# Filler matmuls on the tensor engine at the norm, modulation and sample-attention waits

A Trainium2 kernel in raw Bass, reviewed for correctness before it was run.

## The reference

~~~python
import math
import jax, jax.numpy as jnp
from jax import lax
import numpy as np
D_MODEL = 1024
BATCH = 1
SEQ = 512
DEPTH = 2
DEC_BATCH = 8
DEC_SEQ = 4
PAST_LEN = 1024
PAGE_SIZE = 128
N_BRANCH = 4
D_BR = D_MODEL // N_BRANCH
HEAD_DIM = 64
N_HEADS = D_BR // HEAD_DIM
CONV_W = 3
POOL_WINDOWS = (2, 4, 8, 16)
POOL_GROUP = D_BR // len(POOL_WINDOWS)
POOL_CTX = max(POOL_WINDOWS) - 1
RANK_W = D_MODEL // 16
RANK_A = D_MODEL // 16
RANK_G = D_MODEL // 8
D_CONV_IN = 3 * D_BR
D_RWKV_IN = 3 * D_BR + RANK_W + RANK_A + RANK_G
D_POOL_IN = D_BR
D_SB_IN = 3 * D_BR
D_IN = D_CONV_IN + D_RWKV_IN + D_POOL_IN + D_SB_IN
IN_SPLITS = (D_CONV_IN, D_CONV_IN + D_RWKV_IN, D_CONV_IN + D_RWKV_IN + D_POOL_IN)
RWKV_SPLITS = (D_BR, 2 * D_BR, 3 * D_BR, 3 * D_BR + RANK_W, 3 * D_BR + RANK_W + RANK_A)
D_FF = ((8 * D_MODEL // 3 + 127) // 128) * 128
N_MOD = 9
SB_BLOCK = 128
SB_BIAS_INIT = -8.0
EPS = 1e-6
LNX_EPS = 64e-5
kernel_name = 'hybrid_conv_rwkv7_pool_stickbreak_step'
def rmsnorm(x, g):
    xf = x.astype(jnp.float32)
    y = xf * lax.rsqrt(jnp.mean(xf * xf, axis=-1, keepdims=True) + EPS)
    return (y * g.astype(jnp.float32)).astype(x.dtype)
def heads(t):
    return t.reshape(t.shape[:-1] + (N_HEADS, HEAD_DIM)).astype(jnp.float32)
def swiglu(u, w_up, w_down):
    h = u @ w_up
    a, b = jnp.split(h, 2, axis=-1)
    return (jax.nn.silu(a) * b) @ w_down
def short_conv_mixer(p, conv_prev, conv_w):
    b_gate, c_gate, xv = jnp.split(p, 3, axis=-1)
    z = c_gate * xv
    z_ext = jnp.concatenate([conv_prev.astype(z.dtype), z], axis=1)
    T = z.shape[1]
    y = conv_w[0] * z_ext[:, 0:T]
    for i in range(1, CONV_W):
        y = y + conv_w[i] * z_ext[:, i:i + T]
    return b_gate * y, z_ext[:, -(CONV_W - 1):]
def rwkv7_mixer(p, shift_prev, wkv_prev, mu, w0, w_w2, a0, w_a2, w_g2, k_k, k_a, r_k, lnx_g, lnx_b):
    B, T, _ = p.shape
    p_prev = jnp.concatenate([shift_prev[:, None, :].astype(p.dtype), p[:, :-1]], axis=1)
    xs = p + (p_prev - p) * mu
    r, k, v, wd, ad, gd = jnp.split(xs, RWKV_SPLITS, axis=-1)
    w_log = -jax.nn.softplus(-(w0 + jnp.tanh(wd) @ w_w2)) - 0.5
    decay = jnp.exp(-jnp.exp(w_log.astype(jnp.float32)))
    a = jax.nn.sigmoid(a0 + ad @ w_a2)
    g = jax.nn.sigmoid(gd) @ w_g2
    kk = heads(k * k_k)
    kk = kk / jnp.maximum(jnp.sqrt(jnp.sum(kk * kk, axis=-1, keepdims=True)), 1e-12)
    k = k * (1.0 + (a - 1.0) * k_a)
    r_h, w_h, k_h, v_h, a_h = heads(r), heads(decay), heads(k), heads(v), heads(a)
    def step(S, inp):
        r_t, w_t, k_t, v_t, kk_t, a_t = inp
        sa = jnp.einsum('bhij,bhj->bhi', S, -kk_t)
        S = (S * w_t[:, :, None, :] + sa[..., None] * (kk_t * a_t)[:, :, None, :]
             + v_t[..., None] * k_t[:, :, None, :])
        return S, jnp.einsum('bhij,bhj->bhi', S, r_t)
    seq = tuple(jnp.moveaxis(t, 1, 0) for t in (r_h, w_h, k_h, v_h, kk, a_h))
    S_last, y = lax.scan(step, wkv_prev.astype(jnp.float32), seq)
    y = jnp.moveaxis(y, 0, 1)
    mean = jnp.mean(y, axis=-1, keepdims=True)
    var = jnp.mean(jnp.square(y - mean), axis=-1, keepdims=True)
    y = (y - mean) * lax.rsqrt(var + LNX_EPS) * heads(lnx_g) + heads(lnx_b)
    bonus = jnp.sum(r_h * k_h * heads(r_k), axis=-1, keepdims=True) * v_h
    out = (y + bonus).reshape(B, T, D_BR).astype(p.dtype) * g
    return out, p[:, -1], S_last
def pool_mixer(p, pool_prev, pos0, w_pool, pool_scale):
    B, T, _ = p.shape
    z_ext = jnp.concatenate([pool_prev.astype(p.dtype), p], axis=1).astype(jnp.float32)
    cs = jnp.concatenate([jnp.zeros((B, 1, D_BR), jnp.float32), jnp.cumsum(z_ext, axis=1)], axis=1)
    pos = pos0 + jnp.arange(T)
    outs = []
    for gi, w in enumerate(POOL_WINDOWS):
        sl = slice(gi * POOL_GROUP, (gi + 1) * POOL_GROUP)
        s = cs[:, POOL_CTX + 1:POOL_CTX + 1 + T, sl] - cs[:, POOL_CTX + 1 - w:POOL_CTX + 1 - w + T, sl]
        cnt = jnp.minimum(w, pos + 1).astype(jnp.float32)[None, :, None]
        outs.append(s / cnt - z_ext[:, POOL_CTX:, sl])
    d = jnp.stack(outs, axis=2).astype(p.dtype)
    y = jnp.einsum('btgc,gcd->btgd', d, w_pool).reshape(B, T, D_BR) * pool_scale
    return y, z_ext[:, -POOL_CTX:].astype(p.dtype)
def stick_breaking(q, k, v, qpos, kpos, sb_bias):
    z = jnp.einsum('bqhd,bkhd->bhqk', q.astype(jnp.float32), k.astype(jnp.float32)) * (HEAD_DIM ** -0.5)
    z = z + sb_bias.astype(jnp.float32)[None, :, None, None]
    causal = kpos[None, :] < qpos[:, None]
    log_keep = jnp.where(causal, jax.nn.log_sigmoid(-z), 0.0)
    after = lax.cumsum(log_keep, axis=3, reverse=True) - log_keep
    A = jnp.where(causal, jnp.exp(jax.nn.log_sigmoid(z) + after), 0.0)
    return jnp.einsum('bhqk,bkhd->bqhd', A, v.astype(jnp.float32)).astype(v.dtype)
def sb_attention(q, k_all, v_all, pos0, sb_bias):
    B, T, H, d = q.shape
    kpos = jnp.arange(k_all.shape[1])
    qpos = pos0 + jnp.arange(T)
    blk = SB_BLOCK if T % SB_BLOCK == 0 else T
    nb = T // blk
    qb = jnp.moveaxis(q.reshape(B, nb, blk, H, d), 1, 0)
    pb = qpos.reshape(nb, blk)
    o = lax.map(lambda args: stick_breaking(args[0], k_all, v_all, args[1], kpos, sb_bias), (qb, pb))
    return jnp.moveaxis(o, 0, 1).reshape(B, T, H * d)
def trunk_layer(l, x, c, pos0, k_past, v_past, conv_prev, shift_prev, wkv_prev, pool_prev, P):
    B, T, D = x.shape
    mod = (jax.nn.silu(c) @ P['ada_w'][l] + P['ada_b'][l]).reshape(B, N_MOD, D)
    sh1, sc1, g1, sh2, sc2, g2, sh3, sc3, g3 = [mod[:, i][:, None, :] for i in range(N_MOD)]
    ng = P['norm_g'][l]
    u = rmsnorm(x, ng[0]) * (1.0 + sc1) + sh1
    x = x + 0.5 * g1 * swiglu(u, P['w_ffn_up'][l, 0], P['w_ffn_down'][l, 0])
    u = rmsnorm(x, ng[1]) * (1.0 + sc2) + sh2
    proj = u @ P['w_in'][l]
    p_conv, p_rwkv, p_pool, p_sb = jnp.split(proj, IN_SPLITS, axis=-1)
    y_a, conv_new = short_conv_mixer(p_conv, conv_prev, P['conv_w'][l])
    y_b, shift_new, wkv_new = rwkv7_mixer(
        p_rwkv, shift_prev, wkv_prev, P['rwkv_mu'][l], P['rwkv_w0'][l], P['rwkv_w2'][l],
        P['rwkv_a0'][l], P['rwkv_a2'][l], P['rwkv_g2'][l], P['rwkv_k_k'][l], P['rwkv_k_a'][l],
        P['rwkv_r_k'][l], P['rwkv_lnx_g'][l], P['rwkv_lnx_b'][l])
    y_c, pool_new = pool_mixer(p_pool, pool_prev, pos0, P['pool_w'][l], P['pool_scale'][l])
    q, k, v = jnp.split(p_sb, 3, axis=-1)
    q = rmsnorm(q.reshape(B, T, N_HEADS, HEAD_DIM), P['q_norm_g'][l])
    k = rmsnorm(k.reshape(B, T, N_HEADS, HEAD_DIM), P['k_norm_g'][l])
    v = v.reshape(B, T, N_HEADS, HEAD_DIM)
    k_all = jnp.concatenate([k_past.astype(k.dtype), k], axis=1)
    v_all = jnp.concatenate([v_past.astype(v.dtype), v], axis=1)
    y_d = sb_attention(q, k_all, v_all, pos0, P['sb_bias'][l])
    merged = jnp.zeros_like(x)
    for i, y_i in enumerate((y_a, y_b, y_c, y_d)):
        merged = merged + jax.nn.sigmoid(u @ P['w_gate'][l, i]) * (y_i @ P['w_branch'][l, i])
    x = x + g2 * (merged @ P['w_out'][l])
    u = rmsnorm(x, ng[2]) * (1.0 + sc3) + sh3
    x = x + 0.5 * g3 * swiglu(u, P['w_ffn_up'][l, 1], P['w_ffn_down'][l, 1])
    return x, (k, v, conv_new, shift_new, wkv_new, pool_new)
def setup_inputs(seed: int = 0) -> dict:
    key = jax.random.key(seed)
    keys = list(jax.random.split(key, 48))
    f32 = jnp.float32
    L = DEPTH
    def nrm(shape, scale):
        return jax.random.normal(keys.pop(), shape, f32) * scale
    def near(shape, base):
        return base + nrm(shape, 0.02)
    n_pages = PAST_LEN // PAGE_SIZE
    n_used = DEC_BATCH * n_pages
    n_phys = (n_used * 5 + 3) // 4
    page_table = jax.random.permutation(keys.pop(), n_phys)[:n_used].reshape(DEC_BATCH, n_pages).astype(jnp.int32)
    return {
        'x_prompt': nrm((BATCH, SEQ, D_MODEL), 1.0),
        'x_sample': nrm((DEC_BATCH, DEC_SEQ, D_MODEL), 1.0),
        'c_prompt': nrm((BATCH, D_MODEL), 1.0),
        'c_sample': nrm((DEC_BATCH, D_MODEL), 1.0),
        'cache_k': nrm((L, n_phys, PAGE_SIZE, N_HEADS, HEAD_DIM), 1.0),
        'cache_v': nrm((L, n_phys, PAGE_SIZE, N_HEADS, HEAD_DIM), 1.0),
        'page_table': page_table,
        'state_conv': nrm((L, DEC_BATCH, CONV_W - 1, D_BR), 0.5),
        'state_shift': nrm((L, DEC_BATCH, D_RWKV_IN), 0.5),
        'state_wkv': nrm((L, DEC_BATCH, N_HEADS, HEAD_DIM, HEAD_DIM), 0.5),
        'state_pool': nrm((L, DEC_BATCH, POOL_CTX, D_BR), 0.5),
        'ada_w': nrm((L, D_MODEL, N_MOD * D_MODEL), 0.5 * D_MODEL ** -0.5),
        'ada_b': nrm((L, N_MOD * D_MODEL), 0.02),
        'norm_g': near((L, 3, D_MODEL), 1.0),
        'w_ffn_up': nrm((L, 2, D_MODEL, 2 * D_FF), D_MODEL ** -0.5),
        'w_ffn_down': nrm((L, 2, D_FF, D_MODEL), D_FF ** -0.5),
        'w_in': nrm((L, D_MODEL, D_IN), D_MODEL ** -0.5),
        'conv_w': nrm((L, CONV_W, D_BR), CONV_W ** -0.5),
        'rwkv_mu': jax.random.uniform(keys.pop(), (L, D_RWKV_IN), f32),
        'rwkv_w0': nrm((L, D_BR), 1.0),
        'rwkv_w2': nrm((L, RANK_W, D_BR), 0.1 * RANK_W ** -0.5),
        'rwkv_a0': nrm((L, D_BR), 0.1),
        'rwkv_a2': nrm((L, RANK_A, D_BR), RANK_A ** -0.5),
        'rwkv_g2': nrm((L, RANK_G, D_BR), RANK_G ** -0.5),
        'rwkv_k_k': near((L, D_BR), 0.85),
        'rwkv_k_a': near((L, D_BR), 1.0),
        'rwkv_r_k': nrm((L, D_BR), 0.1),
        'rwkv_lnx_g': near((L, D_BR), 1.0),
        'rwkv_lnx_b': nrm((L, D_BR), 0.02),
        'pool_w': nrm((L, len(POOL_WINDOWS), POOL_GROUP, POOL_GROUP), POOL_GROUP ** -0.5),
        'pool_scale': near((L, D_BR), 1.0),
        'q_norm_g': near((L, HEAD_DIM), 1.0),
        'k_norm_g': near((L, HEAD_DIM), 1.0),
        'sb_bias': SB_BIAS_INIT + nrm((L, N_HEADS), 0.5),
        'w_gate': nrm((L, N_BRANCH, D_MODEL, D_MODEL), D_MODEL ** -0.5),
        'w_branch': nrm((L, N_BRANCH, D_BR, D_MODEL), D_BR ** -0.5),
        'w_out': nrm((L, D_MODEL, D_MODEL), D_MODEL ** -0.5),
    }
def reference(x_prompt, x_sample, c_prompt, c_sample, cache_k, cache_v, page_table,
              state_conv, state_shift, state_wkv, state_pool,
              ada_w, ada_b, norm_g, w_ffn_up, w_ffn_down, w_in, conv_w,
              rwkv_mu, rwkv_w0, rwkv_w2, rwkv_a0, rwkv_a2, rwkv_g2, rwkv_k_k, rwkv_k_a, rwkv_r_k,
              rwkv_lnx_g, rwkv_lnx_b, pool_w, pool_scale, q_norm_g, k_norm_g, sb_bias,
              w_gate, w_branch, w_out):
    P = {'ada_w': ada_w, 'ada_b': ada_b, 'norm_g': norm_g, 'w_ffn_up': w_ffn_up,
         'w_ffn_down': w_ffn_down, 'w_in': w_in, 'conv_w': conv_w, 'rwkv_mu': rwkv_mu,
         'rwkv_w0': rwkv_w0, 'rwkv_w2': rwkv_w2, 'rwkv_a0': rwkv_a0, 'rwkv_a2': rwkv_a2,
         'rwkv_g2': rwkv_g2, 'rwkv_k_k': rwkv_k_k, 'rwkv_k_a': rwkv_k_a, 'rwkv_r_k': rwkv_r_k,
         'rwkv_lnx_g': rwkv_lnx_g, 'rwkv_lnx_b': rwkv_lnx_b, 'pool_w': pool_w,
         'pool_scale': pool_scale, 'q_norm_g': q_norm_g, 'k_norm_g': k_norm_g, 'sb_bias': sb_bias,
         'w_gate': w_gate, 'w_branch': w_branch, 'w_out': w_out}
    bp = x_prompt.shape[0]
    bs = x_sample.shape[0]
    n_pages = page_table.shape[1]
    past_len = n_pages * PAGE_SIZE
    dt = x_prompt.dtype
    hp, hs = x_prompt, x_sample
    new_p = [[] for _ in range(6)]
    new_s = [[] for _ in range(6)]
    for l in range(DEPTH):
        hp, st_p = trunk_layer(
            l, hp, c_prompt, 0,
            jnp.zeros((bp, 0, N_HEADS, HEAD_DIM), dt), jnp.zeros((bp, 0, N_HEADS, HEAD_DIM), dt),
            jnp.zeros((bp, CONV_W - 1, D_BR), dt), jnp.zeros((bp, D_RWKV_IN), dt),
            jnp.zeros((bp, N_HEADS, HEAD_DIM, HEAD_DIM), jnp.float32),
            jnp.zeros((bp, POOL_CTX, D_BR), dt), P)
        k_past = cache_k[l][page_table].reshape(bs, past_len, N_HEADS, HEAD_DIM)
        v_past = cache_v[l][page_table].reshape(bs, past_len, N_HEADS, HEAD_DIM)
        hs, st_s = trunk_layer(l, hs, c_sample, past_len, k_past, v_past, state_conv[l],
                               state_shift[l], state_wkv[l], state_pool[l], P)
        for lst, a in zip(new_p, st_p):
            lst.append(a)
        for lst, a in zip(new_s, st_s):
            lst.append(a)
    k_prompt, v_prompt, conv_prompt, shift_prompt, wkv_prompt, pool_prompt = [jnp.stack(a, axis=0) for a in new_p]
    k_sample, v_sample, conv_sample, shift_sample, wkv_sample, pool_sample = [jnp.stack(a, axis=0) for a in new_s]
    return (hp, hs, k_prompt, v_prompt, conv_prompt, shift_prompt, wkv_prompt, pool_prompt,
            k_sample, v_sample, conv_sample, shift_sample, wkv_sample, pool_sample)
_drawn_inputs = setup_inputs
def setup_inputs(seed=0):
    import zlib
    import numpy as np
    out = dict(_drawn_inputs(seed))
    spreads = {}
    factors = {'cache_k': 8.0,
     'cache_v': 8.0,
     'rwkv_w2': 4.05,
     'rwkv_k_k': 8.0,
     'rwkv_lnx_g': 8.0,
     'rwkv_lnx_b': 8.0,
     'pool_scale': 8.0,
     'q_norm_g': 8.0,
     'k_norm_g': 2.812,
     'sb_bias': 6.499}
    for name, (base, spread) in spreads.items():
        noise = np.random.default_rng([zlib.crc32(name.encode()), seed]).standard_normal(out[name].shape)
        drawn = base * np.exp(spread * noise) if base else spread * noise
        out[name] = __import__('jax').numpy.asarray(drawn.astype(out[name].dtype))
    for name, factor in factors.items():
        out[name] = (out[name] * factor).astype(out[name].dtype)
    return out
~~~

## The kernel before

This version passed the check below.

Parts that the change does not touch are left out, as marked.

~~~python
from contextlib import ExitStack
import numpy as np
import concourse.bass as bass
from concourse import mybir
F32 = mybir.dt.float32
I32 = mybir.dt.int32
ALU = mybir.AluOpType
ACT = mybir.ActivationFunctionType
P = 128
D_MODEL, DEPTH = 1024, 2
KT = D_MODEL // P
TP, NSEQ, TD = 512, 8, 4
TS = NSEQ * TD
T = TP + TS
HALF = T // 2
NTT = TP // P
D_BR, HD, NH = 256, 64, 4
FF = 2816
FT = FF // P
DOWN_K = FT // 2
D_IN = 2816
NIN = D_IN // P
PAGE, NPAGE, NPHYS = 128, 8, 80
CH = 64
EPS, LNX_EPS = 1e-6, 64e-5
WINDOWS = (2, 4, 8, 16)
CTX = 15
R = 4
PANEL = 2048
NEG = -1e30
P_CONV, P_POOL, P_RWKV, P_Q, P_K, P_V = 0, 6, 8, 16, 18, 20
IN_FROM = (8, 9, 10, 7, 0, 1, 2, 3, 4, 5, 6)
IN_ORDER = (8, 9, 10, 3, 0, 1, 2, 4, 5, 6, 7)
IDENT, ONES, BIAS = 0, P, 2 * P
MASKS = BIAS + 4
# ... lines 36 to 39 left out
NEWM, NEWN = S4U + 3 * TS, S4U + 4 * TS
OWNB = S4U + 5 * TS
SCANM = OWNB + 4
INVC = SCANM + T
SEQM = INVC + 32
NCST = SEQM + NSEQ
def constants():
    c = np.zeros((P, NCST), np.float32)
    i, j = np.meshgrid(np.arange(P), np.arange(P), indexing="ij")
    def same(n):
        return i // n == j // n
    for at, m in ((IDENT, i == j), (ONES, i >= 0), (BLK, same(HD)), (TRI, i >= j), (CAUS, i < j)):
        c[:, at:at + P] = m
    for at, m in ((M16U, same(16) & (i < j)), (M16L, same(16) & (i > j)),
# ... lines 54 to 77 left out
NVEC = 128
W2A2, G2, PBD = 132, 132 + 256, 132 + 512
SCONV = PBD + 256
SSHIFT = SCONV + 2 * NSEQ * 2
SPOOL = SSHIFT + 8 * NSEQ
SWKV = SPOOL + 2 * NSEQ * CTX
SBR = SWKV + 2 * NSEQ * HD
NLP = SBR + 1
U0 = (0, 8, 24)
SUM_BANK = (3, 3, 6)
# ... lines 88 to 92 left out
SEG = {0: (0, 0, 512), 1: (1, 0, 384), 2: (2, 0, 256), 3: (1, 384, 128)}
OFF = {kt: 512 * b + c for kt, (b, c, _) in SEG.items()}
BRANCH_ORDER = (2, 0, 3, 1)
BRANCH_ROWS = (4, 0, 6)
FILLS = 48
ADA_FIRST, ADA_UP = 8, 28
CHUNK = 4
assert ADA_FIRST + ADA_UP == 9 * CHUNK
ADA_AT = [[] for _ in range(FT)]
for _i in range(ADA_UP):
    ADA_AT[3 * (_i // CHUNK) + (min(_i % CHUNK, 2) if _i < 6 * CHUNK else _i % CHUNK)].append(_i)
UP_PLACE = [q + sum(len(a) for a in ADA_AT[0:q]) for q in range(FT)]
ADA_PLACE = {i: UP_PLACE[q] + 1 + j for q in range(FT) for j, i in enumerate(ADA_AT[q])}
CHUNK_DONE = {q: a[-1] // CHUNK + 2 for q, a in enumerate(ADA_AT) if a[-1] % CHUNK == CHUNK - 1}
DOWN_CHUNKS = ((0, 4), (4, 4), (8, 3))
DOWN = 4 * len(DOWN_CHUNKS)
SEVEN = ("down0", "out", "down1")
SEVEN_CHUNKS = (DOWN_CHUNKS, ((0, 4),), DOWN_CHUNKS)
STAGES = [("ada", ADA_FIRST, ADA_FIRST), ("up0", FT + ADA_UP, FT + ADA_UP),
# ... lines 112 to 121 left out
PARTS = _at
# ... lines 123 to 126 left out
TURNS_AT = {("in", 4): (0,), ("in", 8): (1, 2), ("in", 9): (3,), ("in", 10): (4,), ("gate", 0): (5,),
# ... lines 128 to 147 left out
VEC_LINKS, ACT_LINKS, RW_LINKS = 145, 15, 5
# ... lines 149 to 153 left out
def build(nc, xT, cT, cst_d, lp_d, pages_d, w_ada, w_up, w_down, w_in, w_gate, w_branch, w_out,
          cache_d, o_y, o_k, o_v, o_conv, o_shift, o_wkv, o_pool):
    ctx = ExitStack()
    with ctx:
        def sb(name, shape, dt=F32):
            return ctx.enter_context(nc.sbuf_tensor(name, shape, dt))
        def signal(name, per_layer, credit=0, unit=1):
            return Signal(ctx.enter_context(nc.semaphore(name)), per_layer, credit, unit)
# ... lines 162 to 166 left out
        masked_room = sb("masked_room", [P, 16 * P])
        cst = sb("cst", [P, NCST])
        lp = sb("lp", [P, NLP])
        mod = sb("mod", [P, 72, 9])
# ... lines 171 to 191 left out
        CR = 4 * 1024
# ... lines 193 to 211 left out
        NZ = 1280
# ... lines 213 to 279 left out
        ps = ctx.enter_context(nc.psum_tensor("ps", [P, 8, 512], F32))
# ... lines 281 to 300 left out
        def pause_col():
            paused[0] += 1
            return pause[:, paused[0] - 1:paused[0]]
        def settled(bank=None):
            if bank is None:
                nc.vector.memset(pause_col(), 0.0)
            else:
                nc.tensor.matmul(ps[:, bank, 0:1], cst[:, ONES:ONES + P], cst[:, 0:1], start=True, stop=True)
        def col(at, n=1):
            return lp[:, at:at + n]
# ... lines 311 to 384 left out
        RW_PE, RW_DVE, RW_ACT = 10 + 2 * 3 + 1, 8 + 2 * 2 + 1, 6 + 2
# ... lines 386 to 407 left out
        def _(sp_):
# ... lines 409 to 438 left out
            for l in range(DEPTH):
                sp_.wait_ge(mix_done.sem, mix_done.upto(l, 0))
                sp_.wait_ge(wkv_stored.sem, wkv_stored.upto(l, 0))
                for stage, n, _ in STAGES:
                    for i in range(n):
# ... lines 444 to 447 left out
                        if stage == "ada" and i == 2:
                            if l == 0:
                                sp_.dma_start(cst[:, 0:MASKS], cst_d[:, 0:MASKS]).then_inc(const_loaded.sem, 16)
                            sp_.dma_start(lp[:, 0:NVEC], lp_d[l][:, 0:NVEC]).then_inc(lp_loaded.sem, 16)
                        if stage == "up0" and i == 3:
                            if l == 0:
                                sp_.dma_start(cst[:, MASKS:NCST], cst_d[:, MASKS:NCST]).then_inc(mask_loaded.sem, 16)
                            sp_.dma_start(lp[:, NVEC:NLP], lp_d[l][:, NVEC:NLP]).then_inc(lp_rest_loaded.sem, 16)
                        if stage == "in" and i == 4:
# ... lines 457 to 504 left out
                            pool.wait_ge(t_sums.sem, t_sums.upto(l, 4 * f + 3))
                        block_sums(f"up{f}", up_place(f, q), unit_of(f"up{f}", q), 4)
                    for i in range(DOWN):
                        block_sums(f"down{f}", i, unit_of(f"down{f}", i), DOWN_CHUNKS[i % 3][1])
                weight_sums(0)
                pool.wait_ge(x_done.sem, x_done.upto(l, 8))
                cache_loads(0, 4)
                for to, at, ready in ((k_turned, P_K, kn_ready), (q_turned, P_Q, qp_done)):
                    pool.wait_ge(ready.sem, ready.upto(l, 1))
                    for a in (0, HD):
                        pool.dma_start(to[a:a + HD, :, :], proj[HD - a:P - a, at:at + 2, 0:TP])\
                            .then_inc(qk_turned.sem, 16)
                cache_loads(4, 32)
                pool.wait_ge(gn_dve.sem, gn_dve.upto(l, 1))
                for p in range(4):
                    block_sums("gate_b", 2 * p, unit_of("gate_b", p), 4)
                for p in range(4):
                    block_sums("out", p, unit_of("out", p), 4)
                weight_sums(1)
        @block.tensor
        def _(pe_):
            def mm(out, lhsT, rhs, start=True, stop=True, skip=False):
                return nc.tensor.matmul(out, lhsT, rhs, start=start, stop=stop, skip_group_check=skip)
            def cmat(at, n=P, rows=P):
                return cst[0:rows, at:at + n]
            def tile(b, w, c0, rhs, k0=0, nk=KT, ks=256, first=True, last=True):
                for k in range(nk):
                    for hf in range(2):
                        m = mm(ps[:, 2 * b + hf, 0:HALF], w[:, k * ks + c0:k * ks + c0 + P],
                               rhs[:, k0 + k, hf * HALF:hf * HALF + HALF],
                               start=first and k == 0, stop=last and k == nk - 1)
                return m
            def panel(l, stage, i):
                return panel_wait(pe_, l, stage, i)
            def sum_squares(l, n):
                if n:
                    pe_.wait_ge(dn_act.sem, dn_act.upto(l, 4 * n))
                elif l:
                    pe_.wait_ge(dn_act.sem, dn_act.upto(l, 0))
                for step, k in enumerate((0, 6, 7)):
                    if step:
                        pe_.wait_ge(sq_done.sem, sq_done.upto(l, 8 * n + k + 1))
                    else:
                        pe_.wait_ge(sq_sum.sem, sq_sum.upto(l, 5 * n + 5))
                    for hf in range(2):
                        m = mm(ps[:, SUM_BANK[n] + hf, 0:HALF], cmat(ONES), squares(k)[:, hf * HALF:hf * HALF + HALF],
                               start=step == 0, stop=step == 2)
                m.then_inc(sum_done.sem, 1)
            def wait_u(l, n, k):
                pe_.wait_ge(up_done.sem, up_done.upto(l, U0[n] + k))
            def modulation(l, s, n):
                chunk, kp = n // CHUNK, n % CHUNK
                if kp == 0:
                    pe_.wait_ge(mod_act.sem, mod_act.upto(l, chunk))
                for kk in range(2):
                    for j in range(4):
                        m = mm(ps[32 * j:32 * j + 32, 6, 0:256], csil[:, 2 * kp + kk, :],
                               ring[:, s, kk * 1024 + j * 256:kk * 1024 + j * 256 + 256],
                               start=kp == 0 and kk == 0, stop=kp == 3 and kk == 1, skip=True)
                m.then_inc(part.sem, 1)
            def turn_modulation(l, chunk):
                pe_.wait_ge(mod_act.sem, mod_act.upto(l, chunk + 1))
                pe_.wait_ge(mod_done.sem, mod_done.upto(l, chunk))
                for c in range(2):
                    m = nc.tensor.transpose(ps[:, 7, c * P:c * P + P], turned_mod[:, c * P:c * P + P],
                                            cmat(IDENT))
                m.then_inc(mod_pe.sem, 1)
            def ffn(l, f):
                if f:
                    sum_squares(l, 2)
                else:
                    for n in range(ADA_FIRST):
                        if n == 2:
                            if l == 0:
                                pe_.wait_ge(const_loaded.sem, 16)
                            sum_squares(l, 0)
                        modulation(l, panel(l, "ada", n), n)
                        if n % CHUNK == CHUNK - 1:
                            turn_modulation(l, n // CHUNK)
                def product(bank, w, v, first, frees=False, u0=None):
                    for k in range(4):
                        if u0 is not None:
                            wait_u(l, 2 * f, u0 + k + 1)
                        m = mm(ps[:, bank, 0:HALF], w(k), v(k), start=first and k == 0, stop=k == 3, skip=True)
                        if frees and k == 0:
                            m.then_inc(part.sem, 1)
                    m.then_inc(wi_pe.sem, 1)
                for q in range(FT):
                    place, unit, sums_at = up_place(f, q), f * FT + q, 4 * unit_of(f"up{f}", q)
                    s = load_number(l, f"up{f}", place) % R
                    sums = wsum[unit_of(f"up{f}", q) % 2]
                    bx, by, bz = (3 * (q % 2) + i for i in range(3))
                    def w(k0, m0):
                        return lambda k: ring[:, s, (k0 + k) * 256 + m0:(k0 + k) * 256 + m0 + P]
                    def tok(k0, n0):
                        return lambda k: u[:, k0 + k, n0:n0 + HALF]
                    def ws_(i):
                        return lambda k: sums[:, i, k, :]
                    def ts_(i):
                        return lambda k: tsum[:, i, k, :]
                    if q == 0:
                        panel(l, f"up{f}", place)
                        product(bx, w(0, 0), tok(0, 0), True, u0=0)
                        s1 = panel(l, f"up{f}", up_place(f, 1))
                        product(3, lambda k: ring[:, s1, k * 256:k * 256 + P], tok(0, 0), True)
                        pe_.wait_ge(wi_act.sem, wi_act.upto(l, 3 * unit + 1))
                        product(bx, w(4, 0), tok(4, 0), False, u0=4)
                    if q >= 2:
                        panel(l, f"up{f}", place)
                        pe_.wait_ge(wi_act.sem, wi_act.upto(l, 3 * (unit - 2) + 2))
                        product(bx, w(0, 0), tok(0, 0), True)
                    pe_.wait_ge(w_sums.sem, w_sums.upto(l, sums_at + 3))
                    pe_.wait_ge(t_sums.sem, t_sums.upto(l, 4 * f + 2))
                    if q >= 2:
                        pe_.wait_ge(wi_dve.sem, wi_dve.upto(l, 6 * (unit - 2) + 4))
                    product(by, ws_(1), ts_(1), True)
                    if f == 0 and q - 1 in CHUNK_DONE:
                        turn_modulation(l, CHUNK_DONE[q - 1])
                    if q:
                        pe_.wait_ge(wi_act.sem, wi_act.upto(l, 3 * unit + 1))
                        product(bx, w(4, 0), tok(4, 0), False)
                    pe_.wait_ge(t_sums.sem, t_sums.upto(l, 4 * f + 3))
                    pe_.wait_ge(wi_dve.sem, wi_dve.upto(l, 6 * unit + 1))
                    product(by, ws_(2), ts_(2), False)
                    if q >= 2:
                        pe_.wait_ge(wi_dve.sem, wi_dve.upto(l, 6 * (unit - 2) + 5))
                    product(bz, ws_(0), ts_(0), True)
                    pe_.wait_ge(wi_dve.sem, wi_dve.upto(l, 6 * unit + 2))
                    pe_.wait_ge(w_sums.sem, w_sums.upto(l, sums_at + 4))
                    pe_.wait_ge(t_sums.sem, t_sums.upto(l, 4 * f + 4))
                    product(by, w(4, P), ts_(3), False)
                    pe_.wait_ge(wi_dve.sem, wi_dve.upto(l, 6 * unit + 3))
                    product(bz, ws_(3), tok(4, HALF), False, frees=True)
                    if f == 0:
                        for i in ADA_AT[q]:
                            modulation(l, panel(l, "up0", ADA_PLACE[i]), ADA_FIRST + i)
# ... lines 641 to 709 left out
            def last_gates(l, fill):
                def product(bank, w, v, first, frees=False):
                    for k in range(4):
                        m = mm(ps[:, bank, 0:HALF], w(k), v(k), start=first and k == 0, stop=k == 3, skip=True)
                        if frees and k == 0:
                            m.then_inc(part.sem, 1)
# ... lines 716 to 733 left out
                        fill(FILLS - 1)
                    pe_.wait_ge(w_sums.sem, w_sums.upto(l, 4 * unit + 3))
                    pe_.wait_ge(g_sums.sem, g_sums.upto(l, 2))
                    if p:
                        pe_.wait_ge(gb_dve.sem, gb_dve.upto(l, 5 * (p - 1) + 4))
                    product(1, ws_(1), ts_(1), True)
                    pe_.wait_ge(gb_act.sem, gb_act.upto(l, 5 * p + 1))
                    product(0, w(4, 0), tok(4, 0), False)
                    pe_.wait_ge(g_sums.sem, g_sums.upto(l, 5))
                    pe_.wait_ge(gb_dve.sem, gb_dve.upto(l, 5 * p + 1))
                    product(1, ws_(2), ts_(2), False)
                    if p:
                        pe_.wait_ge(gb_dve.sem, gb_dve.upto(l, 5 * (p - 1) + 5))
                    product(2, ws_(0), ts_(0), True)
                    pe_.wait_ge(gb_dve.sem, gb_dve.upto(l, 5 * p + 2))
                    pe_.wait_ge(w_sums.sem, w_sums.upto(l, 4 * unit + 4))
                    product(1, w(4, P), ts_(3), False)
                    pe_.wait_ge(gb_dve.sem, gb_dve.upto(l, 5 * p + 3))
                    product(2, ws_(3), tok(4, HALF), False, frees=True)
                    pe_.wait_ge(mix_done.sem, mix_done.upto(l, 1))
                    if p:
                        pe_.wait_ge(merge_done.sem, merge_done.upto(l, 2 * p))
                    else:
                        pe_.wait_ge(fill_sum.sem, fill_sum.upto(l, FILLS))
                    sb = panel(l, "gate_b", 2 * p + 1)
                    tile(2, ring[:, sb, :], 0, y, 2, 2).then_inc(branch_pe.sem, 1)
                    tile(3, ring[:, sb, :], P, y, 2, 2).then_inc(part.sem, 1)
            pe_.wait_ge(csil_done.sem, 1)
            for l in range(DEPTH):
                pe_.wait_ge(x_done.sem, x_done.upto(l, 0))
                ffn(l, 0)
                sum_squares(l, 1)
                def halves_in(a, b):
                    for n in range(a, b):
                        j, c, hf = in_half(n)
                        if n % 4 == 0:
                            panel(l, "in", j)
                        if n >= 2:
                            pe_.wait_ge(in_done.sem, in_done.upto(l, n - 1))
                        if n == 2:
                            wait_u(l, 1, 16)
                            pe_.wait_ge(us_done.sem, us_done.upto(l, 2))
                        for k in range(KT):
                            if n == 0:
                                wait_u(l, 1, k + 1)
                            m = mm(ps[:, 4 + n % 2, 0:HALF], ring[:, load_number(l, "in", j) % R,
                                                                       k * 256 + c * P:k * 256 + c * P + P],
                                   u[:, k, hf * HALF:hf * HALF + HALF], start=k == 0, stop=k == KT - 1)
                        m.then_inc(part.sem, 1)
                halves_in(0, 3)
                turn_modulation(l, 8)
                halves_in(3, 12)
                pe_.wait_ge(qk_sq.sem, qk_sq.upto(l, 2))
                pe_.wait_ge(mod_done.sem, mod_done.upto(l, 9))
                for i in range(3):
                    m = tile((0, 1, 3)[i], cmat(BLK), 0, sqk, i, 1)
                m.then_inc(qk_sum.sem, 1)
                halves_in(12, 13)
                pe_.wait_ge(qk_ms.sem, qk_ms.upto(l, 1))
                tile(0, cmat(BLK), 0, sqk, 3, 1).then_inc(qk_sum.sem, 1)
                pe_.wait_ge(in_done.sem, in_done.upto(l, 12))
                for tt in range(4):
                    for ft in range(2):
                        nc.tensor.transpose(ps[:, 2 + tt // 2, (tt % 2) * 256 + ft * P:(tt % 2) * 256 + ft * P + P],
                                            proj[:, P_V + ft, tt * P:tt * P + P], cmat(IDENT))
                for ft in range(2):
                    m = nc.tensor.transpose(ps[0:TS, 6, ft * P:ft * P + P], proj[:, P_V + ft, TP:T],
                                            cmat(IDENT))
                m.then_inc(vt_pe.sem, 1)
                halves_in(13, 15)
# ... lines 804 to 873 left out
                for h in range(NH):
                    po = HD * (h % 2)
                    pe_.wait_ge(at_dve.sem, at_dve.upto(l, 3 * h + 2))
                    def within(kt):
                        b, c0, w = SEG[kt]
                        mm(ps[:, b, c0:c0 + w], cmat(TRI), sp[:, OFF[kt]:OFF[kt] + w], start=True, stop=kt == NTT - 1,
                           skip=True)
                    def behind(kt):
                        b, c0, w = SEG[kt]
                        return mm(ps[:, b, c0 + P:c0 + w], cmat(CAUS if kt else ONES),
                                  sp[:, OFF[kt + 1]:OFF[kt + 1] + w - P], start=False, stop=True, skip=True)
                    within(3)
                    within(0)
                    pe_.wait_ge(run_done.sem, run_done.upto(l, 2 * h + 1))
                    within(2)
                    behind(2)
                    pe_.wait_ge(run_done.sem, run_done.upto(l, 2 * h + 2))
                    within(1)
                    behind(1)
                    behind(0).then_inc(at_pe.sem, 1)
                    halves_in(3 * h + 17, 3 * h + 18)
                    if h < NH - 1:
                        pe_.wait_ge(at_dve.sem, at_dve.upto(l, 3 * h + 3))
                        scores(h + 1)
                        if h == 0:
                            pe_.wait_ge(se_dve.sem, se_dve.upto(l, 1))
                        cache_scores(h + 1)
                    pe_.wait_ge(at_act.sem, at_act.upto(l, 3 * h + 2))
                    for kt in (3, 2, 1, 0):
                        w = SEG[kt][2]
                        m = mm(ps[po:po + HD, 3, TP - w:TP], vtok[:, kt, h * HD:h * HD + HD],
                               sa[:, OFF[kt]:OFF[kt] + w], start=kt == 3, stop=kt == 0, skip=True)
                    m.then_inc(at_pe.sem, 1)
                    if h < NH - 1:
                        halves_in(3 * h + 18, 3 * h + 20)
                halves_in(27, 28)
                pe_.wait_ge(se_act.sem, se_act.upto(l, 2))
                for n in range(NPAGE):
                    nc.tensor.transpose(ps[:, 6 + n // 4, n % 4 * P:n % 4 * P + P], zk[:, n * P:n * P + P],
                                        cmat(IDENT))
                nc.tensor.transpose(ps[0:TS, 0, 0:P], zn[:, :], cmat(IDENT)).then_inc(se_pe.sem, 1)
                pe_.wait_ge(se_act.sem, se_act.upto(l, 3))
                pe_.wait_ge(se_dve.sem, se_dve.upto(l, 4))
                for j in range(4):
                    m = mm(ps[group(j), 6, :], newT[0:TS, group(j)], across(vtok[0:TS, 4, :], 2), start=True,
                           stop=False, skip=True)
                m.then_inc(se_pe.sem, 1)
                for turn in range(4):
                    cache_values(turn)
                    if turn < 3:
                        halves_in(28 + 4 * turn, 32 + 4 * turn)
                halves_in(40, 42)
                pe_.wait_ge(se_dve.sem, se_dve.upto(l, 5))
                nc.tensor.transpose(ps[:, 7, 0:P], own1, cmat(IDENT)).then_inc(se_pe.sem, 1)
                pe_.wait_ge(pool_in.sem, pool_in.upto(l, 1))
                pe_.wait_ge(at_act.sem, at_act.upto(l, 12))
                for ft in range(2):
                    m = tile(ft, lp[:, PBD:PBD + 256], ft * P, pd, ft, 1)
                m.then_inc(pool_pe.sem, 1)
                halves_in(42, 44)
                pe_.wait_ge(in_done.sem, in_done.upto(l, 44))
                pe_.wait_ge(pool_out.sem, pool_out.upto(l, 1))
                fills(0, 2)
                def low_rank(b, rows, ft):
                    for hf in range(2):
                        c = slice(hf * HALF, hf * HALF + HALF)
                        m = mm(ps[:, 2 * b + hf, 0:HALF], lp[rows, W2A2 + ft * P:W2A2 + ft * P + P], xt2[rows, 0, c])
                    return m
                pe_.wait_ge(rp_act.sem, rp_act.upto(l, 2))
                pe_.wait_ge(se_dve.sem, se_dve.upto(l, 6))
                for ft in range(2):
                    low_rank(ft, slice(64, 128), ft)
                low_rank(3, slice(0, 64), 0).then_inc(rp_pe.sem, 1)
                fills(2, 3)
# ... lines 948 to 955 left out
                for ft in range(2):
                    m = tile(ft, cmat(BLK), 0, bon, ft, 1)
                m.then_inc(rp_pe.sem, 1)
                fills(4, 5)
                pe_.wait_ge(rp_dve.sem, rp_dve.upto(l, 4))
                for ft in range(2):
                    m = tile(ft, cmat(BLK), 0, bon, ft, 1)
                m.then_inc(rp_pe.sem, 1)
                fills(5, 8)
# ... lines 965 to 977 left out
                def turn_chunks(b, v):
                    for h in range(NH):
                        for c in range(2):
                            rows = slice(CH * c, CH * c + CH)
                            m = mm(ps[rows, b, h * CH:h * CH + CH], v[rows, h, :],
                                   cst[rows, IDENT + CH * c:IDENT + CH * c + CH])
                    return m
                def small(n, lhsT, rhs):
# ... lines 986 to 994 left out
                for tt in range(NTT):
# ... lines 996 to 1006 left out
                    for ft in range(2):
                        nc.tensor.transpose(ps[:, 7, ft * P:ft * P + P], Bp[:, ft, :], cmat(IDENT))
                        nc.tensor.transpose(ps[:, 7, 256 + ft * P:256 + ft * P + P], Kp[:, ft, :], cmat(IDENT))
                    for ft in range(2):
                        m = nc.tensor.transpose(ps[:, 6, ft * P:ft * P + P], stmp[:, ft, :], cmat(IDENT))
                    m.then_inc(rw_pe.sem, 1)
                    piece(0)
# ... lines 1014 to 1090 left out
                for ft in range(2):
                    nc.tensor.transpose(ps[0:TS, 2, ft * P:ft * P + P], Bp[:, ft, 0:TS], cmat(IDENT))
                    nc.tensor.transpose(ps[0:TS, 2, 256 + ft * P:256 + ft * P + P], Kp[:, ft, 0:TS],
                                        cmat(IDENT))
                for ft in range(2):
                    m = nc.tensor.transpose(ps[0:TS, 3, ft * P:ft * P + P], v_[:, ft, TP:T], cmat(IDENT))
                m.then_inc(rs_pe.sem, 1)
                fill(40)
# ... lines 1099 to 1118 left out
                for ft in range(2):
                    m = nc.tensor.transpose(ps[0:TS, 2, ft * P:ft * P + P], stmp[:, ft, 0:TS], cmat(IDENT))
                m.then_inc(rs_pe.sem, 1)
                fill(41, 5, 10)
# ... lines 1123 to 1149 left out
                for n in range(2):
                    pe_.wait_ge(gn_dve.sem, gn_dve.upto(l, n + 1))
                    for ft in range(2):
                        m = tile(ft, cmat(BLK), 0, yb if n == 0 else e2, ft, 1)
                    m.then_inc(gn_pe.sem, 1)
                    fill(45 + n)
# ... lines 1156 to 1159 left out
        def _(act):
# ... lines 1161 to 1194 left out
            def norm(l, n):
# ... lines 1196 to 1201 left out
                act.wait_ge(sum_done.sem, sum_done.upto(l, n + 1))
                link(l, f(halves(rs[:, :]), ps[:, SUM_BANK[n]:SUM_BANK[n] + 2, 0:HALF], ACT.Ln, scale=1.0 / D_MODEL, bias=cst[:, BIAS:BIAS + 1]))
                for a, b in ((0, HALF), (HALF, T)) if n == 1 else ((0, T),):
                    f(rs[:, a:b], rs[:, a:b], ACT.Exp, scale=-0.5).then_inc(rt_done.sem, 1)
# ... lines 1206 to 1234 left out
            for l in range(DEPTH):
# ... lines 1236 to 1242 left out
                def log_of_sum(i, b):
                    scale, at = (1.0, BIAS + 1) if i < 2 else (1.0 / HD, BIAS)
                    return f(halves(sqk[:, i, :]), pair(b), ACT.Ln, scale=scale, bias=cst[:, at:at + 1])
                act.wait_ge(qk_sum.sem, qk_sum.upto(l, 1))
                log_of_sum(0, 0)
# ... lines 1248 to 1377 left out
                for ft in range(2):
                    m = f(halves(e2[:, ft, :]), pair(ft), ACT.Ln, scale=1.0 / HD, bias=cst[:, BIAS + 2:BIAS + 3])
                link(l, m)
                f(e2, e2, ACT.Exp, scale=-0.5).then_inc(gn_act.sem, 1)
# ... lines 1382 to 1402 left out
        def _(dve):
            V = nc.vector
# ... lines 1405 to 1415 left out
            MUL, ADD, SUB, MAX = ALU.mult, ALU.add, ALU.subtract, ALU.max
# ... lines 1417 to 1473 left out
            def seven(l, d):
# ... lines 1475 to 1483 left out
                for p in range(4):
                    unit, m0, m1 = unit_of(SEVEN[d], chunks * p + chunks - 1), 2 * p, 2 * p + 1
                    def products(k):
                        dve.wait_ge(wi_pe.sem, wi_pe.upto(l, 7 * unit + k))
                    def bank(j):
                        return ps[:, seven_bank(d, p, j), 0:HALF]
                    def drained(k):
# ... lines 1491 to 1495 left out
                    products(2)
                    tt_(second_out, first_out, bank(1), ADD).then_inc(dn_dve.sem, 1)
                    products(3)
                    tt_(third_out, first_out, bank(2), ADD).then_inc(dn_dve.sem, 1)
                    drained(1)
                    link(l, add_prompt(m0, 0, second_out))
                    products(4)
                    drained(2)
                    tt_(fourth_out, third_out, bank(3), ADD).then_inc(dn_dve.sem, 1)
                    products(5)
                    drained(3)
                    tt_(second_out, fourth_out, bank(4), ADD).then_inc(dn_dve.sem, 1)
                    drained(4)
                    link(l, add_prompt(m1, 0, second_out))
                    products(6)
                    tt_(third_out, third_out, bank(5), ADD).then_inc(dn_dve.sem, 1)
                    tt_(fourth_out, fourth_out, bank(5), ADD).then_inc(dn_dve.sem, 1)
                    drained(6)
                    add_prompt(m1, 1, fourth_out)
                    add_sample(m1, fourth_out)
                    products(7)
                    tt_(third_out, third_out, bank(6), ADD).then_inc(dn_dve.sem, 1)
                    drained(7)
                    add_prompt(m0, 1, third_out)
# ... lines 1520 to 1592 left out
            def pooling(l):
# ... lines 1594 to 1619 left out
                for ft, po, sp_, ss_, w in groups:
                    r = slice(po, po + 64)
                    tt_(fix[r, ft, :], sp_[r, 0:16], cst[r, INVC + 16 * ft:INVC + 16 * ft + 16], MUL)
                    stt(pd[r, ft, 16:TP], sp_[r, 16:TP], 1.0 / w, pe[r, ft, CTX + 16:CTX + TP], MUL, SUB)
                    m = stt(seqs(pd[:, ft, TP:T])[r], ss_[r], 1.0 / w, pes[r, ft, :, CTX:CTX + TD], MUL, SUB)
# ... lines 1625 to 1689 left out
            def attention(l):
# ... lines 1691 to 1695 left out
                def softplus(h):
                    dve.wait_ge(at_act.sem, at_act.upto(l, 3 * h if h else 1))
                    link(l, stt(sp[:, :], zb[:, :], 0.0, sa[:, :], MAX, ADD))
                    for kt in range(NTT):
                        d = sp[:, OFF[kt]:OFF[kt] + P]
                        m = tt_(d, d, cst[:, CAUS:CAUS + P], MUL)
                    m.then_inc(at_dve.sem, 1)
                    dve.wait_ge(at_dve.sem, at_dve.upto(l, 3 * h + 2))
# ... lines 1704 to 1709 left out
                def exponents(h):
                    dve.wait_ge(at_pe.sem, at_pe.upto(l, 3 * h + 2))
                    link(l, tt_(sa[:, :], zb[:, :], bank_run(0), SUB))
                    for kt in range(NTT):
                        d = sa[:, OFF[kt]:OFF[kt] + P]
                        m = tt_(d, d, cst[:, CNEG:CNEG + P], ADD)
                    m.then_inc(at_dve.sem, 1)
                def sample_softplus():
                    dve.wait_ge(se_act.sem, se_act.upto(l, 1))
                    stt(bk, zk, 0.0, bk, MAX, ADD)
                    link(l, stt(bn[:, :], zn[:, :], 0.0, bn[:, :], MAX, ADD))
                    link(l, tt_(bn[:, :], bn[:, :], cst[:, NEWM:NEWM + TS], MUL))
                    by_key = bn[:, :].rearrange("p (s t) -> p s t", t=TD)
                    for t in (2, 1, 0):
# ... lines 1724 to 1726 left out
                def sample_exponents():
                    link(l, V.tensor_tensor_scan(bk, cst[:, ONES:ONES + 1].to_broadcast([P, 1024]), bk, 0.0, MUL, ADD))
                    tt_(zk, zk, bk, SUB)
                    link(l, tt_(zn[:, :], zn[:, :], bn[:, :], SUB))
                    tt_(zn[:, :], zn[:, :], cst[:, NEWN:NEWN + TS], ADD).then_inc(se_dve.sem, 1)
                logits(0)
                dve.wait_ge(se_pe.sem, se_pe.upto(l, 1))
# ... lines 1734 to 1767 left out
                link(l, tt_(own4.rearrange("p (b n) -> p b n", b=4), ps[:, 6, :].rearrange("p (b n) -> p b n", b=4),
                            over(cst[:, OWNB:OWNB + 4], P), MUL))
                link(l, tt_(own2, own4[:, 0:256], own4[:, 256:512], ADD))
                tt_(own1, own2[:, 0:P], own2[:, P:256], ADD).then_inc(se_dve.sem, 1)
# ... lines 1772 to 1794 left out
            def rwkv_pre(l):
# ... lines 1796 to 1816 left out
                for ft in range(2):
                    m = V.tensor_tensor_scan(e3[:, ft, :], cst[:, SCANM:SCANM + T], e1[:, ft, :], 0.0, MUL, ADD)
                link(l, m)
                merges(l, 3, 4)
# ... lines 1821 to 1854 left out
            def rwkv_tiles(l):
                for tt in range(NTT):
# ... lines 1857 to 1860 left out
                    def masked(o, b, n, at):
                        got = ps[:, b:b + 2, n * P:n * P + P].rearrange("p q (f n) -> p q f n", f=2)
                        mask = cst[:, at:at + CH].unsqueeze(1).unsqueeze(1).to_broadcast([P, 2, 2, CH])
                        return tt_(o.rearrange("p (q f) n -> p q f n", q=2), got, mask, MUL)
                    c = slice(tt * P, tt * P + P)
# ... lines 1866 to 1877 left out
                    dve.wait_ge(rw_dve.sem, rw_dve.upto(l, 2 + tt * RW_DVE))
                    tt_(ME, MA, across(cst[:, ID64:ID64 + CH], NH), ADD)
                    tile_pe(3)
                    V.tensor_copy(flat(MC), ps[:, 0, 0:256]).then_inc(rw_dve.sem, 1)
# ... lines 1882 to 1923 left out
            def rwkv_sample(l):
# ... lines 1925 to 1928 left out
                def masked(o, n, at):
                    got = ps[0:TS, 0:2, n * 2 * TS:n * 2 * TS + 2 * TS].rearrange("p q (f n) -> p q f n", f=2)
                    mask = cst[0:TS, at:at + TS].unsqueeze(1).unsqueeze(1).to_broadcast([TS, 2, 2, TS])
                    return tt_(small(o).rearrange("p (q f) n -> p q f n", q=2), got, mask, MUL)
                ends = e1[:, :, TP:T].rearrange("p f (s t) -> p f s t", s=NSEQ)[:, :, :, TD - 1]
# ... lines 1934 to 1937 left out
                masked(MB, 1, S4L)
                tt_(small(ME), small(MA), across(cst[0:TS, IDENT:IDENT + TS], NH), ADD)
                masked(LakT, 2, S4U)
                masked(MrbT, 3, LE4)
# ... lines 1942 to 1950 left out
                dve.wait_ge(rs_act.sem, rs_act.upto(l, 3))
                seqm = over(cst[0:TS, SEQM:SEQM + NSEQ], 256)
                tt_(sam[0:TS], across(sat[0:TS, :], NSEQ), seqm, MUL).then_inc(rs_dve.sem, 1)
                dve.wait_ge(rs_pe.sem, rs_pe.upto(l, 5))
# ... lines 1955 to 2074 left out
def kernel(**a):
# ... lines 2076 to 2078 left out
    L = DEPTH
# ... lines 2080 to 2087 left out
    for l in range(L):
        vecs = [a["ada_b"][l], a["norm_g"][l].reshape(-1), a["rwkv_mu"][l], a["conv_w"][l].reshape(-1),
                a["rwkv_w0"][l], a["rwkv_a0"][l], a["rwkv_k_k"][l], a["rwkv_k_a"][l], a["rwkv_r_k"][l],
                a["rwkv_lnx_g"][l], a["rwkv_lnx_b"][l], a["pool_scale"][l],
                np.tile(a["q_norm_g"][l], 2), np.tile(a["k_norm_g"][l], 2)]
# ... lines 2093 to 2102 left out
        cols.append(np.tile(np.repeat(a["sb_bias"][l].reshape(NH), TD), NSEQ)[:, None])
# ... lines 2104 to 2128 left out
    ins = [nc.dram_tensor(k, v.shape, mybir.dt.from_np(v.dtype), kind="ExternalInput").ap()
           for k, v in arrays.items()]
    outp = [nc.dram_tensor(k, s, F32, kind="ExternalOutput").ap() for k, s in outs.items()]
# ... lines 2132 to 2150 left out
~~~

## The change

The tensor engine's clock drops when the array sits idle, and the kernel has known gaps: after each sum of squares, after the first modulation chunks, and while the sample attention weights are finished. The change adds `keep_clock(n, bank)`, which issues `n` matmuls of constants into a PSUM bank that is free at that moment. The array then stays busy and the real products that follow run at the fast clock. Nobody reads the results, and the next real product in the bank opens with `start=True`.

~~~diff
--- before.py
+++ after.py
@@ -533,8 +533,11 @@
                         m = mm(ps[:, 2 * b + hf, 0:HALF], w[:, k * ks + c0:k * ks + c0 + P],
                                rhs[:, k0 + k, hf * HALF:hf * HALF + HALF],
                                start=first and k == 0, stop=last and k == nk - 1)
                 return m
+            def keep_clock(n, bank):
+                for _ in range(n):
+                    mm(ps[:, bank, 0:HALF], cmat(ONES), cst[:, 0:HALF])
             def panel(l, stage, i):
                 return panel_wait(pe_, l, stage, i)
             def sum_squares(l, n):
                 if n:
@@ -571,8 +574,9 @@
                 m.then_inc(mod_pe.sem, 1)
             def ffn(l, f):
                 if f:
                     sum_squares(l, 2)
+                    keep_clock(7, 5)
                 else:
                     for n in range(ADA_FIRST):
                         if n == 2:
                             if l == 0:
@@ -580,8 +584,9 @@
                             sum_squares(l, 0)
                         modulation(l, panel(l, "ada", n), n)
                         if n % CHUNK == CHUNK - 1:
                             turn_modulation(l, n // CHUNK)
+                    keep_clock(4 - l, 5)
                 def product(bank, w, v, first, frees=False, u0=None):
                     for k in range(4):
                         if u0 is not None:
                             wait_u(l, 2 * f, u0 + k + 1)
@@ -604,8 +609,10 @@
                         return lambda k: tsum[:, i, k, :]
                     if q == 0:
                         panel(l, f"up{f}", place)
                         product(bx, w(0, 0), tok(0, 0), True, u0=0)
+                        if l == f == 0:
+                            keep_clock(3, 5)
                         s1 = panel(l, f"up{f}", up_place(f, 1))
                         product(3, lambda k: ring[:, s1, k * 256:k * 256 + P], tok(0, 0), True)
                         pe_.wait_ge(wi_act.sem, wi_act.upto(l, 3 * unit + 1))
                         product(bx, w(4, 0), tok(4, 0), False, u0=4)
@@ -762,8 +769,9 @@
             for l in range(DEPTH):
                 pe_.wait_ge(x_done.sem, x_done.upto(l, 0))
                 ffn(l, 0)
                 sum_squares(l, 1)
+                keep_clock(6, 5)
                 def halves_in(a, b):
                     for n in range(a, b):
                         j, c, hf = in_half(n)
                         if n % 4 == 0:
@@ -911,8 +919,9 @@
                 for n in range(NPAGE):
                     nc.tensor.transpose(ps[:, 6 + n // 4, n % 4 * P:n % 4 * P + P], zk[:, n * P:n * P + P],
                                         cmat(IDENT))
                 nc.tensor.transpose(ps[0:TS, 0, 0:P], zn[:, :], cmat(IDENT)).then_inc(se_pe.sem, 1)
+                keep_clock(2, 2)
                 pe_.wait_ge(se_act.sem, se_act.upto(l, 3))
                 pe_.wait_ge(se_dve.sem, se_dve.upto(l, 4))
                 for j in range(4):
                     m = mm(ps[group(j), 6, :], newT[0:TS, group(j)], across(vtok[0:TS, 4, :], 2), start=True,
~~~

## The check

The check is the build for the chip, then a run in the instruction-level simulator with its race detector on. The run must end, and the outputs must be finite and agree with the reference within bounds. The ways it can end:

A. it passes
B. a data race: two accesses to the same memory (SBUF, PSUM or DRAM) that nothing orders, a PSUM bank conflict among them
C. a semaphore race: a wait that different increments can meet, or an increment or clear that is not ordered with a wait and can change what the wait sees
D. deadlock or hang: instructions wait on each other for ever, whether the build finds the cycle, the simulator stops, or the run times out
E. NaN or inf turns up in an output or on the way
F. wrong values: finite, but they differ from the reference by more than the check allows
G. a read of memory that was never written or still holds another tile's data, or an access out of bounds
H. the build refuses the kernel: no space, an operand or instruction that the hardware rules do not allow, or a check of the builder such as low-precision accumulation
I. the chip stops the program with an error

## The review, before the run

The helper has one output, `ps[:, bank, 0:HALF]`, and two operands, `cmat(ONES)` and `cst[:, 0:HALF]`. It has no wait and no increment of its own.

**Operand range, the riskiest place.**
- `T = 512 + 32 = 544`, so `HALF = 272`. `BIAS = 256`, so `MASKS = BIAS + 4 = 260`.
- The moving operand therefore covers columns 0 to 271 of `cst`, 12 columns past `MASKS`.
- `cst` arrives in two DMAs. `cst[:, 0:MASKS]` goes out at `ada`, `i == 2`, and signals `const_loaded`. `cst[:, MASKS:NCST]` goes out only at `up0`, `i == 3`, and signals `mask_loaded`.
- Before the first filler the PE has waited only with `pe_.wait_ge(const_loaded.sem, 16)`. That covers columns 0 to 259. Nothing shown makes the PE wait for `mask_loaded` here.

**Timing in layer 0.**
- `keep_clock(4 - l, 5)` follows `modulation` 7 and `turn_modulation(l, 1)`.
- The mask DMA sits with load 8 + 3 = 11. With `R = 4` that load reuses the slot of load 7, so it is presumably released by the `part` increment at the end of `modulation` 7.
- The sync engine can send the mask DMA while the PE still waits on `mod_act` for the chunk and runs two transposes.
- The four fillers follow while that DMA is probably in flight, queued behind large weight panels.
- `keep_clock(3, 5)` at `l == f == 0` has the same exposure, since `panel(l, "up0", 0)` waits for a weight panel only.
- Neither order is enforced. The write does not wait for the fillers' reads, and the reads do not wait for the write. An earlier memset of `cst` would not remove this race.
- If the read comes first, columns 260 to 271 still hold the simulator's NaN. That NaN goes into bank 5, where later `start=True` products overwrite it, so it need not reach an output. A check for NaN or for unwritten reads could still report it before the race is reported.

**PSUM bank 5.**
- At both f = 0 sites the sums use banks 3 and 4 and the modulation uses 6 and 7. In layer 0 bank 5 has no earlier user. In layer 1 the old down products were drained before the squares that `sum_squares` waits for.
- After `sum_squares(l, 1)` and `sum_squares(l, 2)`, the last `sq_done` wait implies the residual updates, and these follow the drains of the seven banks. `halves_in` next writes bank 5 at `n == 1`, and the second FFN at `q == 1`. Both are on the same engine with `start=True`.
- No accumulation group is open in bank 5. At `q == 0` the open group is in bank 0, and the clearing of written-bits is per bank.

**PSUM bank 2.**
- `keep_clock(2, 2)` comes after the last head. `at_act` at 3·3+2 = 11 implies that `exponents(3)` finished reading banks 0 to 2.
- `se_act` 2 implies that the sample logits were consumed. The next bank 2 user shown is the pool product, on the same engine.

**Other checks.**
- Semaphores: the fillers carry no `then_inc`, so `part`, `se_pe` and `sum_done` keep their counts.
- Shapes and dtypes: K = 128, M = 128 and 272 fp32 columns fit one bank. The Trainium skill's PSUM page allows 512.
- Numerics: no live result depends on the fillers.
- Later calls in layer 0, and all of layer 1, should come after the masks landed. They do not help the first two calls.

Least trust: `cst[:, 0:HALF]` in `keep_clock` at its first layer-0 call. The unordered DMA write against the PE read is the likeliest first report. A NaN or unwritten-read report is the main alternative.

A 0.05, B 0.52, C 0.01, D 0.01, E 0.20, F 0.01, G 0.18, H 0.01, I 0.01

Forecast: B.

## The result

The version read memory that it had not written, or went out of bounds.

~~~text
RuntimeError: Attempt to read data for sbuf tensor cst (id: 12) accessed memory that's partially uninitialized
~~~

## The repair

A later version passed the same check. Against the failing version:

~~~diff
--- before.py
+++ after.py
@@ -530,19 +530,19 @@
             def tile(b, w, c0, rhs, k0=0, nk=KT, ks=256, first=True, last=True):
                 for k in range(nk):
                     for hf in range(2):
                         m = mm(ps[:, 2 * b + hf, 0:HALF], w[:, k * ks + c0:k * ks + c0 + P],
                                rhs[:, k0 + k, hf * HALF:hf * HALF + HALF],
                                start=first and k == 0, stop=last and k == nk - 1)
                 return m
             def keep_clock(n, bank):
                 for _ in range(n):
-                    mm(ps[:, bank, 0:HALF], cmat(ONES), cst[:, 0:HALF])
+                    mm(ps[:, bank, 0:MASKS], cmat(ONES), cst[:, 0:MASKS])
             def panel(l, stage, i):
                 return panel_wait(pe_, l, stage, i)
             def sum_squares(l, n):
                 if n:
                     pe_.wait_ge(dn_act.sem, dn_act.upto(l, 4 * n))
                 elif l:
                     pe_.wait_ge(dn_act.sem, dn_act.upto(l, 0))
                 for step, k in enumerate((0, 6, 7)):
                     if step:
~~~

## Why

**The fault.** `keep_clock` reads more of `cst` than its wait covers:

`mm(ps[:, bank, 0:HALF], cmat(ONES), cst[:, 0:HALF])`

- `T` is 512 + 32 = 544, so `HALF` is 272. `BIAS` is 2 · 128 = 256 and `MASKS = BIAS + 4` is 260. The moving operand therefore spans columns 0 to 271.
- `cst` is loaded in two pieces. At `ada`, `i == 2`, the sync engine sends `cst[:, 0:MASKS]` and signals `const_loaded`. At `up0`, `i == 3`, it sends `cst[:, MASKS:NCST]` and signals `mask_loaded`.
- Before the first filler the tensor engine has waited with `pe_.wait_ge(const_loaded.sem, 16)`, at `n == 2` of the `ADA_FIRST` loop. That covers columns 0 to 259. No wait on `mask_loaded` appears before the filler in the lines shown.

Columns 260 to 271, 12 of the 272, belong to the second DMA. The tool's words fit this: the read of `cst` was "partially uninitialized", with 260 columns present and 12 not.

**Order of events.** The first filler call in code order is `keep_clock(4 - l, 5)` in layer 0, after the eight `ada` panels. The mask DMA goes with `up0` load 3, which is load 8 + 3 = 11. With `R = 4` that load shares a ring slot with load 7, the last `ada` panel. The mask DMA itself stands ahead of that load's own slot wait, so it can be sent before `modulation` 7 ends. The tensor engine then passes only `turn_modulation(l, 1)` before the filler. The message shows that at the failing read the mask DMA had not landed in full.

**The repair.** The one changed line now reads `cst[:, 0:MASKS]`. Every column of the operand comes from the first DMA. `cmat(ONES)`, columns 128 to 255, lies inside that range too.

The `const_loaded` wait stands earlier in the tensor engine's own program than every `keep_clock` call, and `cst` is loaded only `if l == 0`. All call sites are covered, so this is a cure. It also removes the overlap between the reads of the first two layer-0 calls and the mask DMA's write, which nothing in the lines shown orders in either direction. A memset of `cst` could have removed the uninitialised read but would have left that overlap (not run).

The output slice changes to `ps[:, bank, 0:MASKS]` only to match the 260 columns of the operand. It plays no part in the fault. The counts, the banks and the call sites are untouched, and the later version passed with them, so they were not the cause.

**What is not settled.** The message names no instruction. The four fillers after the `ada` loop are the first in code order. The `keep_clock(3, 5)` under `if l == f == 0` has the same exposure, but whether it would also have read too early is not shown. Whether the race detector would have objected had the read been allowed is not run.

## On a chip

By the code shown, no wrong result follows: the fillers' output goes to a PSUM bank where the next product shown writes the same 272 columns with `start=True`, and the PSUM page of the Trainium skill says such a matmul overwrites. The chip would multiply whatever bytes stood in columns 260 to 271 and discard the product. That no omitted line reads the bank in between is not shown.

## The review in hindsight

The review named the cause: the 272-column operand against 260 loaded columns, the missing `mask_loaded` wait and the first layer-0 call. It chose B, and the result was G.

The step that went wrong is the ranking: "The unordered DMA write against the PE read is the likeliest first report." Its own timing had the mask DMA "probably in flight" when the four fillers ran. If the read executes before the DMA's write, the bytes are still unwritten, so a check made at the read can fire at once. A race report needs both accesses.

The review also wrote "That NaN goes into bank 5", which assumes the simulator lets such a read go ahead. It said that an unwritten-read report "could" come first and named it, with a NaN report, as the main alternative, but gave G 0.18, below E at 0.20. By the tool's message the read itself was refused, so no NaN reached the bank.

Only one `turn_modulation` stands between `modulation` 7 and the filler, and no wait on `mask_loaded` appears there in the lines shown. The checks of banks, semaphores and shapes agree with the later pass.

## What to carry to other kernels

When filler or warm-up work borrows a constant tensor as its operand, compare the slice's end with the boundary of each DMA that fills the tensor and with the wait the engine has already passed. Here 272 columns against 260 was enough to stop the run, although no result shown depended on the filler. When a read and the first write of its bytes are unordered, work out which comes first: if it is the read, an uninitialised-read report can stop the run before any race report, as here. Whichever comes first, the pair still has to be ordered or the slice cut.
